# A change to a kernel

A Trainium2 kernel in raw Bass. Each change is traced through the code before it is run; then its result is given, and at the end why.

## The inputs

From the reference program:

~~~python
D_MODEL = 1024
BATCH = 1
SEQ = 512
DEPTH = 1
DEC_BATCH = 8
DEC_SEQ = 8
PAST_LEN = 4096
PAGE_SIZE = 128
N_META = 16
NORM_EPS = 1e-6
CONV_A_DIM = D_MODEL
CONV_A_W = 3
SSD_INNER = 2 * D_MODEL
SSD_HEADDIM = 64
SSD_HEADS = SSD_INNER // SSD_HEADDIM
SSD_STATE = 128
SSD_GROUPS = 4
SSD_HPG = SSD_HEADS // SSD_GROUPS
SSD_CONV_W = 4
SSD_CONV_DIM = SSD_INNER + 2 * SSD_GROUPS * SSD_STATE
SSD_CHUNK = 128
IN_DIM = 3 * CONV_A_DIM + SSD_INNER + SSD_CONV_DIM + SSD_HEADS + 2 * D_MODEL
PEER_HEADS = 8
N_KEYS = 128
N_EXPERTS = N_KEYS * N_KEYS
PEER_TOPK = 16
PEER_QDIM = 256
PEER_HALF = PEER_QDIM // 2
PEER_BLOCK = 256
kernel_name = 'hybrid_shortconv_ssd_peer_step'
_drawn_inputs = setup_inputs
def setup_inputs(seed: int = 0) -> dict:
    key = jax.random.key(seed)
    ks = jax.random.split(key, 32)
    f32 = jnp.float32
    nrm = lambda k, shape, scale: jax.random.normal(k, shape, f32) * scale
    dt_init = jnp.exp(jax.random.uniform(ks[10], (DEPTH, SSD_HEADS), f32, math.log(1e-3), math.log(1e-1)))
    return {
        'x_prompt': nrm(ks[0], (BATCH, SEQ, D_MODEL), 1.0),
        'x_sample': nrm(ks[1], (DEC_BATCH, DEC_SEQ, D_MODEL), 1.0),
        'state_conv_a': nrm(ks[2], (DEPTH, DEC_BATCH, CONV_A_W - 1, CONV_A_DIM), 1.0),
        'state_conv_ssd': nrm(ks[3], (DEPTH, DEC_BATCH, SSD_CONV_W - 1, SSD_CONV_DIM), 1.0),
        'state_ssm': nrm(ks[4], (DEPTH, DEC_BATCH, SSD_HEADS, SSD_HEADDIM, SSD_STATE), 0.1),
        'meta_tokens': nrm(ks[5], (N_META, D_MODEL), 1.0),
        'norm_mix_w': 1.0 + nrm(ks[6], (DEPTH, D_MODEL), 0.02),
        'w_in': nrm(ks[7], (DEPTH, D_MODEL, IN_DIM), D_MODEL ** -0.5),
        'conv_a_w': nrm(ks[8], (DEPTH, CONV_A_W, CONV_A_DIM), CONV_A_W ** -0.5),
        'w_a_out': nrm(ks[9], (DEPTH, CONV_A_DIM, D_MODEL), CONV_A_DIM ** -0.5),
        'ssd_conv_w': nrm(ks[11], (DEPTH, SSD_CONV_W, SSD_CONV_DIM), SSD_CONV_W ** -0.5),
        'ssd_conv_b': nrm(ks[12], (DEPTH, SSD_CONV_DIM), 0.01),
        'ssd_dt_bias': dt_init + jnp.log(-jnp.expm1(-dt_init)),
        'ssd_a_log': jnp.log(jax.random.uniform(ks[13], (DEPTH, SSD_HEADS), f32, 1.0, 16.0)),
        'ssd_d': 1.0 + nrm(ks[14], (DEPTH, SSD_HEADS), 0.1),
        'ssd_norm_w': 1.0 + nrm(ks[15], (DEPTH, SSD_INNER), 0.02),
        'w_ssd_out': nrm(ks[16], (DEPTH, SSD_INNER, D_MODEL), SSD_INNER ** -0.5),
        'w_o': nrm(ks[17], (DEPTH, D_MODEL, D_MODEL), D_MODEL ** -0.5),
        'norm_ffn_w': 1.0 + nrm(ks[18], (DEPTH, D_MODEL), 0.02),
        'peer_w_q': nrm(ks[19], (DEPTH, D_MODEL, PEER_HEADS * PEER_QDIM), D_MODEL ** -0.5),
        'peer_sub_keys': nrm(ks[20], (DEPTH, PEER_HEADS, 2, N_KEYS, PEER_HALF), PEER_HALF ** -0.5),
        'peer_u': nrm(ks[21], (DEPTH, N_EXPERTS, D_MODEL), D_MODEL ** -0.5),
        'peer_v': nrm(ks[22], (DEPTH, N_EXPERTS, D_MODEL), PEER_HEADS ** -0.5),
        'norm_final_w': 1.0 + nrm(ks[23], (D_MODEL,), 0.02),
    }
def setup_inputs(seed=0):
    import zlib
    import numpy as np
    out = dict(_drawn_inputs(seed))
    spreads = {}
    factors = {'ssd_conv_b': 3.666, 'ssd_norm_w': 8.775, 'norm_final_w': 24.361, 'norm_ffn_w': 12.853}
    for name, (base, spread) in spreads.items():
        noise = np.random.default_rng([zlib.crc32(name.encode()), seed]).standard_normal(out[name].shape)
        drawn = base * np.exp(spread * noise) if base else spread * noise
        out[name] = __import__('jax').numpy.asarray(drawn.astype(out[name].dtype))
    for name, factor in factors.items():
        out[name] = (out[name] * factor).astype(out[name].dtype)
    return out
~~~

## The kernel

This version passes the check below. Parts that the changes do not touch are left out, as marked.

~~~python
from contextlib import ExitStack
import concourse.bass as bass
from concourse import mybir
ALU = mybir.AluOpType
ACT = mybir.ActivationFunctionType
AX = mybir.AxisListType
F32 = mybir.dt.float32
F32R = mybir.dt.float32r
BF16 = mybir.dt.bfloat16
U32 = mybir.dt.uint32
P = 128
D = 1024
KT = D // P
N_META, SEQ = 16, 512
DEC_B, DEC_L = 8, 8
TP = N_META + SEQ
TS = DEC_B * DEC_L
T = TP + TS
HF = T // 2
HP = TP - HF
TK = T - N_META
HK = TK // 2
EPS = 1e-6
HEADS, HEADDIM, STATE = 32, 64, 128
GROUPS, HPG = 4, 8
GW = HPG * HEADDIM
XT = 2 * D // P
CT = XT + 2 * GROUPS
HA, HS = 2, 3
LA = HA + TP + DEC_B * (HA + DEC_L)
LS = HS + TP + DEC_B * (HS + DEC_L)
# ... lines 32 to 47 stand in the diff
U_DT = 0
U_PRE = U_DT + N_DT
# ... lines 50 to 55 left out
U_WQ = U_WO + N_WO
U_PEER = U_WQ + N_WQ
UNITS = U_PEER + 2 * NKEYS
PARKED = [*range(U_PRE, U_XBC), *range(U_PARK, U_GA)]
L_WO = U_SO + KT
L_SHIFT = U_WO - L_WO
TURN0 = 4
# ... lines 63 to 73 stand in the diff
        def at(name, off, shape, dt=F32):
            n = 4
            for s in shape[1:]:
                n *= s
            assert base + off + n <= end, (name, off + n, end - base)
            return nc.alloc_sbuf_tensor_at(name, shape, dt, offset=base + off)
        def sem(name):
            return ctx.enter_context(nc.semaphore(name))
        TW = 4 * T
        LSB, LAB = ((4 * w + 31) // 32 * 32 for w in (LS, LA))
        def stack(start):
            pos = [start]
            def put(name, shape, dt=F32):
                n = 4
                for s in shape[1:]:
                    n *= s
                r = at(name, pos[0], shape, dt)
                pos[0] += (n + 31) // 32 * 32
                return r
            return put, pos
        const, pos = stack(0)
        ident = const("ident", [P, P])
# ... lines 96 to 99 left out
        iota = const("iota", [P, P])
        ones_r = const("ones", [P, P], F32R)
        ones = ones_r[:].bitcast(F32)
# ... lines 103 to 108 stand in the diff
        news = const("news", [P, CT, 1 + DEC_B, HS])
        R_HT = pos[0]
        R_RING = R_HT + 2 * KT * TW
        R_XS = R_RING + (RAW + 4) * 4 * D
        R1 = R_XS + XT * TW
        R_TMP = R1 + 2 * KT * TW
        R_X = R_TMP + 18400
        R_MA = R_X + KT * TW
# ... lines 117 to 120 left out
        g_hi = at("g_hi", R_HT, [P, KT, TK], F32R)
        g_lo = at("g_lo", R_HT + KT * TW, [P, KT, TK], F32R)
        raw = at("raw", R_RING, [P, RAW, D])
        w_hi = at("w_hi", R_RING + RAW * 4 * D, [P, 2, D], F32R)
        w_lo = at("w_lo", R_RING + (RAW + 2) * 4 * D, [P, 2, D], F32R)
# ... lines 126 to 168 left out
        zb = [at(f"zb{i}", R_X + 4 * i * TW, [P, 4, TK]) for i in range(2)]
        n_lo = at("n_lo", R_HT, [P, XT, T], F32R)
        sqg = [at(f"sqg{i}", R_HT + (XT - 4 + i) * TW, [P, TK]) for i in range(4)]
        mt = [at(f"mt{i}", R_TMP + i * TW, [P, TK]) for i in range(2)]
# ... lines 173 to 179 stand in the diff
        top = tk("top", [P, 2 * PH, TOPK])
        topi = tk("topi", [P, 2 * PH, TOPK], U32)
        topf = tk("topf", [P, 2 * PH, TOPK])
        best = tk("best", [P, PH, TOPK])
        besti = tk("besti", [P, PH * TOPK], U32)
        bsel = tk("bsel", [P, 2, PH * TOPK], U32)
# ... lines 186 to 204 stand in the diff
        acck = [ps[:, 0:2, 0:HK], ps[:, 2:4, 0:HK]]
        ssp = ps[:, 4:6, 0:HF]
# ... lines 207 to 212 stand in the diff
        s_whi = sem("weights_hi")
        s_w = sem("weights_split")
        s_unit = sem("unit_used")
        s_accf = [sem("acc0_read"), sem("acc1_read")]
# ... lines 217 to 233 left out
        s_h = sem("normed_split")
# ... lines 235 to 275 left out
        s_sc = sem("scores_ready")
        s_scs = sem("scores_copied")
        s_be = sem("softmax_shifted")
        s_bx = sem("softmax_exp")
        s_pk = sem("picks_ready")
        s_pkT = sem("picks_turned")
        s_pks = sem("picks_copied")
# ... lines 283 to 293 stand in the diff
        s_x2 = sem("x_after_experts")
        s_yo = sem("y_ready")
        s_yd = [sem("y_stored0"), sem("y_stored1")]
        s_out = sem("states_stored")
        block = ctx.enter_context(nc.Block())
        def halves(a):
            return a.rearrange("p (a t) -> p a t", a=2)
# ... lines 301 to 304 left out
        def kept(a):
            return a[:, N_META:]
# ... lines 307 to 336 left out
        def _(pool):
            chain = [0]
            def link(ins):
                chain[0] += 1
                ins.then_inc(s_pc, 1)
                pool.wait_ge(s_pc, chain[0])
# ... lines 343 to 362 left out
            def split_unit(r, s, landed, used, hi_done):
                pool.wait_ge(ld[r], landed)
                if used is not None:
                    pool.wait_ge(s_unit, used)
                pool.sem_inc(s_wbeg, 1)
                pool.tensor_scalar(w_hi[:, s, :], raw[:, r, :], 1.0, 1.0, ALU.mult, ALU.mult).then_inc(s_whi, 1)
                pool.wait_ge(s_whi, hi_done)
                pool.tensor_tensor(w_lo[:, s, :], raw[:, r, :], w_hi[:, s, :].bitcast(F32), ALU.subtract)\
# ... lines 371 to 381 stand in the diff
            def unit(n, L, mov_hi, mov_lo, k0=0, start=True, stop=True, slot=None, par=None,
                     ks=(0, KT)):
                s = n % 2 if slot is None else slot
                par = L % 2 if par is None else par
                all_tokens = n is not None and n < U_GA and n not in PARKED[N_A:]
                a, w_ = (acc[par], HF) if all_tokens else (acck[par], HK)
                t0 = 0 if all_tokens or mov_hi.shape[2] == TK else N_META
                for k in range(*ks):
                    wh, wl = (w[:, s, k * P:(k + 1) * P] for w in (w_hi, w_lo))
                    for i, (w, m) in enumerate(((wh, mov_hi), (wh, mov_lo), (wl, mov_hi))):
                        for h in range(2):
                            last = mm(a[:, h, :], w, m[:, k0 + k, t0 + h * w_:t0 + (h + 1) * w_],
                                      start=start and k == 0 and i == 0, stop=stop and k == KT - 1 and i == 2)
                if ks[1] == KT:
                    last.then_inc(s_unit, 1)
            def part(n, k0, k1, mov=(h_hi, h_lo), L=None):
                L = n if L is None else L
                if k0 == 0:
                    if L >= 2:
                        pe.wait_ge(s_accf[L % 2], L // 2)
                    pe.wait_ge(s_w, n + 1)
# ... lines 403 to 578 left out
            two_tiles(U_WQ, U_WQ - L_SHIFT, (g_hi, g_lo), KT)
            for j in range(2, N_WQ):
                tile(U_WQ + j, U_WQ - L_SHIFT + j, g_hi, g_lo)
# ... lines 582 to 648 stand in the diff
        @block.scalar
        def _(act):
            chain = [0]
            def link(ins):
                chain[0] += 1
                ins.then_inc(s_ac, 1)
                act.wait_ge(s_ac, chain[0])
            def square(i, src):
# ... lines 657 to 663 left out
                act.activation(squares_of(i), src, ACT.Square).then_inc(s_sq, 1)
# ... lines 665 to 816 left out
            act.wait_ge(s_unit, U_AO)
# ... lines 818 to 820 left out
            for g in range(GROUPS):
                for j in range(4 * g, 4 * g + 4):
# ... lines 823 to 827 left out
                    act.activation(kept(n_hi[:, j, :]), hf[j % 2][:, 0:TK], ACT.Copy).then_inc(s_nhi, 1)
            for j in range(KT):
                act.wait_ge(s_mf, j + 1)
                act.activation(m_hi[:, j, :], ma[:, j, :], ACT.Copy).then_inc(s_mhi, 1)
            act.dma_start(x[:], xT).then_inc(s_xr, 16)
            for k in range(KT):
                act.wait_ge(s_x1, k + 1)
                square(KT + XT + k, kept(x[:, k, :]))
            deviation(1 + GROUPS)
# ... lines 837 to 906 stand in the diff
                act.dma_start(gbuf[:, hb].rearrange("p b i t -> p b (i t)"),
                              gate_dram[bass.ds(g * 2 + hb, 1)].rearrange("a p b i -> (a p) b i"))\
                    .then_inc(s_gl[hb], 16)
# ... lines 910 to 919 stand in the diff
                        hi_part(0, u, 0)
                if i in (2, 4):
                    act.wait_ge(s_p, 2 * i)
# ... lines 923 to 940 stand in the diff
            deviation(2 + GROUPS)
# ... lines 942 to 944 left out
            act.wait_ge(s_out, 48)
# ... lines 946 to 948 left out
        def _(dve):
            chain = [0]
            def link(ins):
                chain[0] += 1
                ins.then_inc(s_dc, 1)
                dve.wait_ge(s_dc, chain[0])
# ... lines 955 to 1133 left out
            for i in range(KT):
# ... lines 1135 to 1138 left out
                C, X, B = (cxb[i % 2][:, a, :] for a in range(3))
# ... lines 1140 to 1183 left out
            for j in range(KT):
                L = U_SO + j
# ... lines 1186 to 1192 left out
                tt_(m_lo[:, j, :], ma[:, j, :], m_hi[:, j, :].bitcast(F32), ALU.subtract).then_inc(s_m, 1)
            dve.wait_ge(s_xr, 16)
            def add_squares(r, k):
                a = KT * (r - GROUPS - 1) + k
                dve.wait_ge(s_sq, KT + XT + a + 1)
                if k == 1:
                    tt_(sqa[:, 0:TK], squares_of(0)[:, 0:TK], squares_of(1)[:, 0:TK], ALU.add).then_inc(s_sqa, 2)
                else:
                    dve.wait_ge(s_sqa, a)
                    tt_(sqa[:, 0:TK], sqa[:, 0:TK], squares_of(k % 2)[:, 0:TK], ALU.add).then_inc(s_sqa, 1)
            for j in range(KT):
                L = L_WO + j
                dve.wait_ge(s_unit, U_WO + j + 1)
                xj = halves(kept(x[:, j, :]))
                link(tt_(xj, xj, acck[L % 2], ALU.add))
                dve.sem_inc(s_accf[L % 2], 1)
                dve.sem_inc(s_x1, 1)
                if j >= 2:
                    add_squares(1 + GROUPS, j - 1)
            add_squares(1 + GROUPS, KT - 1)
# ... lines 1213 to 1306 stand in the diff
                        dve.wait_ge(s_al[u // 4], g * 16 + 16)
# ... lines 1308 to 1329 stand in the diff
                    add_squares(2 + GROUPS, u - 1)
            add_squares(2 + GROUPS, KT - 1)
            rsqrt(2 + GROUPS, 1.0 / D, KT + XT + 2)
# ... lines 1333 to 1338 left out
def inputs_of(x_prompt, x_sample, state_conv_a, state_conv_ssd, state_ssm, meta_tokens, norm_mix_w, w_in,
# ... lines 1340 to 1342 left out
    A = lambda a: np.asarray(a)
    tokens = np.concatenate([A(meta_tokens), A(x_prompt)[0], A(x_sample).reshape(TS, D)], 0)
    xT = np.ascontiguousarray(tokens.reshape(T, KT, P).transpose(2, 1, 0))
# ... lines 1346 to 1352 left out
    units = np.empty((UNITS, P, D), wi.dtype)
# ... lines 1354 to 1369 left out
    keys = np.ascontiguousarray(A(peer_sub_keys)[0].transpose(3, 0, 1, 2).reshape(P, 2 * PH, NKEYS))
    colp = lambda a: A(a).reshape(-1, P).T
    cols = np.ascontiguousarray(np.concatenate([
        colp(norm_mix_w), colp(norm_ffn_w), colp(norm_final_w),
        A(conv_a_w)[0].reshape(3, KT, P).transpose(2, 1, 0).reshape(P, 3 * KT),
        A(ssd_conv_w)[0].reshape(4, CT, P).transpose(2, 1, 0).reshape(P, 4 * CT),
        colp(ssd_conv_b), colp(ssd_norm_w), colp(np.repeat(A(ssd_d)[0], HEADDIM))], 1))
    heads = np.ascontiguousarray(np.stack([A(ssd_dt_bias)[0], A(ssd_a_log)[0]], 1))
# ... lines 1378 to 1384 stand in the diff
    import numpy as np
    y = yT.transpose(2, 1, 0).reshape(TK, D)
    conv = lambda a: np.ascontiguousarray(a.transpose(2, 3, 1, 0)).reshape(1, 1 + DEC_B, a.shape[3], -1)
# ... lines 1388 to 1405 left out
~~~

## The check

Each version is built for the chip and then run in the instruction-level simulator with its race detector on. The run must end, and the outputs must be finite and agree with the reference within bounds. A version can fail by a data race, a semaphore race, a deadlock, NaN or inf, wrong values, a read of memory that it has not written, or a refusal by the build. The simulator fills memory that was never written with NaN and refuses most reads of bytes that still belong to an earlier tile.

## Change 1, to the kernel above

~~~diff
--- before.py
+++ after.py
@@ -32,16 +32,25 @@
 CHUNKS = [(0, N_META)] + [(N_META + P * c, P) for c in range(SEQ // P)] + [(TP, TS)]
 NC = len(CHUNKS)
 PH, NKEYS, TOPK = 8, 128, 16
-TT = [(t, min(P, TK - t)) for t in range(0, TK, P)]
+NS = TS
+ND = TK - NS
+TT = [(ND, PH // 2)] + [(t, PH) for t in range(0, ND, P)]
 TB = 16
-NB = TK // TB
+NB = ND // TB
 GI = 8
 NG = NKEYS // GI
 LOWEST = -3.0e38
 NT = 8
 NQ = T // NT
-M_TOP = 8 * len(TT) + 4
+UT = [6, 12, 12, 12, 12]
+M_TILE = [sum(UT[:j]) for j in range(len(UT) + 1)]
+M_TOP = M_TILE[-1]
 M_GATE = M_TOP + 2 * NB
+HS_ = 4
+UG = 4
+N_PICK = PH // 2 * TOPK
+N_DOT0 = 12
+V_AT = (0, 2, 4, 6, 7)
 N_DT, N_XBC, N_A, N_Z, N_GB, N_GA, N_AO, N_SO, N_WO, N_WQ = 1, CT, 3 * KT, XT, KT, KT, KT, 2 * KT, KT, 2 * KT
 N_PARK = N_A + N_Z + N_GB
 N_PRE = 4
@@ -63,11 +72,27 @@
 RAW = 4
 COLS = dict(mix=0, ffn=8, fin=16, ca=24, cs=48, cb=144, sn=168, dd=184)
 NCOLS = 200
-def trunk(nc, xT, units, keys, cols, heads, hist_a, hist_s, ssm_in,
+def dots_of(b):
+    return range(N_DOT0 + 2 * b, min(N_DOT0 + 2 * b + 2, N_PICK))
+def sums_at(g, u):
+    if u not in V_AT:
+        return None
+    j = g * len(V_AT) + V_AT.index(u)
+    return j if j < N_PICK else None
+def gathers_after(m):
+    if m < M_TOP:
+        return range((m - 10) // 3, (m - 10) // 3 + UG) if m in (10, 22, 34, 46) else ()
+    if m < M_GATE - 10:
+        j = N_DOT0 + UG + m - M_TOP - 2
+        return (j,) if N_DOT0 + UG <= j < N_PICK + UG else ()
+    g, u = divmod(m - NKEYS + GI - 2, GI)
+    j = sums_at(g, u) if g >= 0 else None
+    return (j + N_PICK + UG,) if j is not None and j + UG < N_PICK else ()
+def trunk(nc, xT, units, keys, cols, heads, hist_a, hist_s, ssm_in, rows_u, rows_v,
           yT, new_a, new_s, ssm_p, ssm_s):
     gate_dram = nc.dram_tensor("gate_scratch", [2 * NG, P, NB, GI // 2 * TB], F32).ap()
     spill = nc.dram_tensor("parked_tiles", [N_PARK, P, T], F32).ap()
-    act_dram = nc.dram_tensor("activation_scratch", [NKEYS, P, TK], F32).ap()
+    act_dram = nc.dram_tensor("activation_scratch", [NKEYS, P, ND], F32).ap()
     base = ((nc.sbuf_base + 63) // 64) * 64
     end = nc.sbuf_usable_end
     with ExitStack() as ctx:
@@ -103,6 +128,7 @@
         fold = const("fold", [2 * HEADS, HEADS])
         col = const("col", [P, NCOLS])
         hd = const("hd", [HEADS, 4])
+        A_HIST = pos[0]
         hista = const("hista", [P, KT, DEC_B, HA])
         hists = const("hists", [P, CT, DEC_B, HS])
         newa = const("newa", [P, KT, 1 + DEC_B, HA])
@@ -173,7 +199,6 @@
         q = at("q", R_XS, [P, 2 * PH, TK])
         tk, tpos = stack(R1)
         sc = tk("sc", [P, 2 * PH, NKEYS])
-        sc2 = tk("sc2", [P, 2 * PH, NKEYS])
         cand = tk("cand", [P, PH, TOPK * TOPK])
         cand2 = tk("cand2", [P, PH, TOPK * TOPK])
         key_sb = tk("key_sb", [P, 2 * PH, NKEYS])
@@ -186,19 +211,33 @@
         bself = tk("bself", [P, 2, PH * TOPK])
         sm = tk("sm", [P, 2, PH])
         pick = tk("pick", [P, 3, PH * TOPK])
-        pickT = at("pickT", R_MA, [P, 3, TK])
-        oh_g = at("oh_g", R_XS, [P, 2, 3, TB, P], BF16)
-        oh_2 = at("oh_2", R_XS + 12 * TB * P, [P, 2, TB, P], BF16)
-        wpart = at("wpart", R_MA + 5 * TW, [P, 3, TK])
-        wb = tk("wb", [P, 3, P], BF16)
-        assert tpos[0] <= R_X
-        iota_b = at("iota_b", R_XS + 16 * TB * P, [P, P], BF16)
-        gt = at("gt", R_TMP, [P, 2, NKEYS, TB])
-        ge = [at(f"ge{i}", R_MA + 3 * TW + i * TW, [P, TK]) for i in range(2)]
-        p_hi = [at("p_hi0", R1, [P, GI, TK], F32R), at("p_hi1", R_HT, [P, GI, TK], F32R)]
-        p_lo = [at("p_lo0", R1 + GI * TW, [P, GI, TK], F32R), at("p_lo1", R_HT + GI * TW, [P, GI, TK], F32R)]
-        abuf = at("abuf", R_XS, [P, 2, GI // 2, TK])
-        gbuf = at("gbuf", R_XS + GI * TW, [P, 2, NB, GI // 2, TB])
+        R_GT = R1 + 2 * GI * ND * 4
+        R_UG = R_GT + 4 * NKEYS * TB
+        assert tpos[0] <= R_UG and R_UG + 3 * 4 * D <= R_X
+        late, lpos = stack(A_HIST)
+        e_hi0 = late("e_hi0", [P, D], F32R)
+        eid = late("eid", [P, N_PICK], U32)
+        pick0 = late("pick0", [P, N_PICK])
+        dots = late("dots", [P, N_PICK])
+        coef = late("coef", [P, N_PICK])
+        pairs = late("pairs", [P, NS])
+        assert lpos[0] <= R_HT
+        mid, mpos = stack(R_MA)
+        pickT = mid("pickT", [P, 3, ND])
+        ge = [mid(f"ge{i}", [P, ND]) for i in range(2)]
+        e_hi1 = mid("e_hi1", [P, D], F32R)
+        ug = [at(f"ug{i}", R_UG + i * 4 * D, [P, D]) for i in range(UG - 1)] + [mid("ug3", [P, D])]
+        g_pair = at("g_pair", R_UG, [P, KT, 2, NS])
+        osb = at("osb", R_UG, [P, D])
+        e_hi = [e_hi0[:], e_hi1[:], w_hi[:, 1, :], w_hi[:, 0, :]]
+        oh_g = at("oh_g", R_XS, [P, 2, TB, P])
+        oh_2 = at("oh_2", R_XS + 8 * TB * P, [P, 2, TB, P])
+        gt = at("gt", R_GT, [P, NKEYS, TB])
+        p_hi = [at("p_hi0", R1, [P, GI, ND], F32R), at("p_hi1", R_HT, [P, GI, ND], F32R)]
+        p_lo = [at("p_lo0", R1 + 4 * GI * ND, [P, GI, ND], F32R),
+                at("p_lo1", R_HT + 4 * GI * ND, [P, GI, ND], F32R)]
+        abuf = at("abuf", R_XS, [P, 2, GI // 2, ND])
+        gbuf = at("gbuf", R_XS + 4 * GI * ND, [P, 2, NB, GI // 2, TB])
         yo = [at(f"yo{i}", R_XS + i * TW, [P, TK]) for i in range(2)]
         ps = ctx.enter_context(nc.psum_tensor("ps", [P, 8, 512], F32))
         acc = [ps[:, 0:2, 0:HF], ps[:, 2:4, 0:HF]]
@@ -207,6 +246,10 @@
         inv = ps[:, 6:8, 0:HF]
         turned = ps[0:NQ, 7, 400:400 + NT]
         S3, S0, S1, S2 = (ps[:, 4 + i, :] for i in range(4))
+        accp = [ps[:, i, 0:ND] for i in range(2)]
+        h_rows = ps[:, 2:4, :]
+        acc_rows = ps[:, 4:6, :]
+        turned_rows = ps[:, 2, 0:KT * NS]
         pair_banks = [ps[:, 6:8, :], ps[:, 4:6, :]]
         ld = [sem(f"unit_loaded{i}") for i in range(RAW)]
         s_wbeg = sem("split_begun")
@@ -283,11 +326,21 @@
         s_oh = sem("one_hots_ready")
         s_gm = sem("gates_built")
         s_gt = sem("gates_copied")
-        s_gs = [sem("gates_stored0"), sem("gates_stored1")]
+        s_gs = sem("gates_stored")
         s_gl = [sem("gates_loaded0"), sem("gates_loaded1")]
         s_al = [sem("activations_loaded0"), sem("activations_loaded1")]
         s_as = [sem("activations_stored0"), sem("activations_stored1")]
         s_scf = sem("scores_read")
+        s_ehi = sem("expert_weights_hi")
+        s_gp = sem("sample_columns_ready")
+        s_hr = sem("sample_rows_ready")
+        s_eid = sem("expert_ids_ready")
+        s_ug = [sem(f"rows_gathered{i}") for i in range(UG)]
+        s_ud = sem("rows_read")
+        s_act = sem("dots_activated")
+        s_osb = sem("sample_outputs_copied")
+        s_ot = sem("sample_outputs_turned")
+        s_xs = sem("sample_outputs_added")
         s_pm = sem("expert_gated")
         s_phi = sem("expert_hi")
         s_p = sem("expert_split")
@@ -371,11 +424,28 @@
                     .then_inc(s_w, 1)
             for n in range(RAW):
                 split_unit(n, n % 2, 16, n - 1 if n >= 2 else None, n + 1)
-            with pool.Fori(1, UNITS // RAW) as i:
+            with pool.Fori(1, U_PEER // RAW) as i:
                 for r in range(RAW):
                     split_unit(r, r % 2, i * 16 + 16, i * RAW + r - 1, i * RAW + r + 1)
-            for n in range(UNITS // RAW * RAW, UNITS):
+            for n in range(U_PEER // RAW * RAW, U_PEER):
                 split_unit(n % RAW, n % 2, 16 * (n // RAW + 1), n - 1, n + 1)
+            def gather(j):
+                if j >= UG:
+                    pool.wait_ge(s_ud, j - UG + 1)
+                table, k = (rows_u, j) if j < N_PICK else (rows_v, j - N_PICK)
+                pool.indirect_dma_start(
+                    out=ug[j % UG][:], out_offset=None, in_=table,
+                    in_offset=bass.IndirectOffsetOnAxis(ap=eid[:, k:k + 1], axis=0)).then_inc(s_ug[j % UG], 16)
+            for m in range(2 * NKEYS):
+                n = U_PEER + m
+                pool.wait_ge(s_ehi, m + 1)
+                pool.wait_ge(s_unit, n - 1)
+                pool.tensor_tensor(w_lo[:, n % 2, :], raw[:, n % RAW, :], e_hi[m % HS_].bitcast(F32), ALU.subtract)\
+                    .then_inc(s_w, 1)
+                if m == 10:
+                    pool.wait_ge(s_eid, 1)
+                for j in gathers_after(m):
+                    gather(j)
         @block.tensor
         def _(pe):
             mm = pe.matmul
@@ -582,67 +652,85 @@
             pe.wait_ge(s_q, N_WQ)
             pe.wait_ge(s_key, 16)
             L0 = U_PEER - L_SHIFT
-            def unit_pair(m, half, mov):
-                for b in range(2):
-                    par = (L0 + b) % 2
-                    pe.wait_ge(s_w, U_PEER + b + 1 + m)
-                    pe.wait_ge(s_accf[par], (L0 + b) // 2 + half)
-                    unit(None, None, mov[0], mov[1], slot=(U_PEER + b) % 2, par=par)
-            def scores(tt):
-                t0, n = TT[tt]
+            def expert_unit(m, c, half, mov, t0):
+                par = (L0 + c) % 2
+                pe.wait_ge(s_w, U_PEER + 1 + m)
+                pe.wait_ge(s_accf[par], half)
+                hi, lo = e_hi[c], w_lo[:, (U_PEER + c) % 2, :]
+                for k in range(KT):
+                    for i, (w, x_) in enumerate(((hi, mov[0]), (hi, mov[1]), (lo, mov[0]))):
+                        last = mm(accp[par], w[:, k * P:(k + 1) * P], x_[:, k, t0:t0 + ND],
+                                  start=k == 0 and i == 0, stop=k == KT - 1 and i == 2)
+                last.then_inc(s_unit, 1)
+            def activations(m):
+                expert_unit(m, m % HS_, (L0 + m) // 2, (g_hi, g_lo), 0)
+            def scores(j):
+                t0, heads = TT[j]
                 for i in range(2 * PH):
-                    last = mm(ps[0:n, 4 + i // 4, i % 4 * P:(i % 4 + 1) * P], q[:, i, t0:t0 + n],
+                    r, p0, n = i, 0, P
+                    if heads < PH:
+                        r, p0, n = i % (2 * heads), i // (2 * heads) * NS, NS
+                    last = mm(ps[p0:p0 + n, 4 + r // 4, r % 4 * P:(r % 4 + 1) * P], q[:, i, t0:t0 + n],
                               key_sb[:, i, :], start=True, stop=True)
                 last.then_inc(s_sc, 1)
-            h_all = (g_hi, g_lo)
+            pe.wait_ge(s_gp, 1)
+            for k in range(KT):
+                last = pe.transpose(h_rows[:, k // 4, k % 4 * P:(k % 4 + 1) * P],
+                                    g_pair[:, k].rearrange("p a t -> p (a t)"), ident[:])
+            last.then_inc(s_hr, 1)
             scores(0)
-            for tt, (t0, n) in enumerate(TT):
-                unit_pair(8 * tt, 4 * tt, h_all)
-                if tt + 1 < len(TT):
-                    pe.wait_ge(s_scs, tt + 1)
-                    if tt:
-                        pe.wait_ge(s_pks, tt)
-                    scores(tt + 1)
-                with pe.Fori(0, 3) as j:
-                    unit_pair(j * 2 + (8 * tt + 2), j + (4 * tt + 1), h_all)
-                if tt + 1 < len(TT):
-                    pe.wait_ge(s_scs, tt + 2)
-                else:
-                    unit_pair(M_TOP - 4, M_TOP // 2 - 2, h_all)
-                pe.wait_ge(s_pk, tt + 1)
-                for i in range(3):
-                    last = pe.transpose(S0[:, i * P:i * P + n], pick[0:n, i, :], ident[0:n, 0:n])
-                last.then_inc(s_pkT, 1)
+            for j in range(len(TT)):
+                for m in range(M_TILE[j], M_TILE[j + 1]):
+                    if m == M_TILE[j] + 2 and j + 1 < len(TT):
+                        pe.wait_ge(s_scs, j + 1)
+                        if j > 1:
+                            pe.wait_ge(s_pks, j - 1)
+                        scores(j + 1)
+                    activations(m)
+                if j:
+                    if j + 1 < len(TT):
+                        pe.wait_ge(s_scs, j + 2)
+                    pe.wait_ge(s_pk, j + 1)
+                    for i in range(3):
+                        last = pe.transpose(S0[:, i * P:(i + 1) * P], pick[:, i, :], ident[:])
+                    last.then_inc(s_pkT, 1)
             def gates(b, par, first):
                 pe.wait_ge(s_oh, b + 1)
                 if not first:
                     pe.wait_ge(s_gt, b)
                 for j in range(TB):
-                    for i in range(3):
-                        last = mm(ps[:, 4 + j // 4, j % 4 * P:(j % 4 + 1) * P], oh_g[:, par, i, j, :],
-                                  oh_2[:, par, j, :], start=i == 0, stop=i == 2)
+                    last = mm(ps[:, 4 + j // 4, j % 4 * P:(j % 4 + 1) * P], oh_g[:, par, j, :], oh_2[:, par, j, :],
+                              start=True, stop=True)
                 last.then_inc(s_gm, 1)
-            unit_pair(M_TOP - 2, M_TOP // 2 - 1, h_all)
-            pe.wait_ge(s_pks, len(TT))
+            pe.wait_ge(s_pks, len(TT) - 1)
             for b in range(2):
                 gates(b, b, b == 0)
-                unit_pair(M_TOP + 2 * b, M_TOP // 2 + b, h_all)
+                for c in range(2):
+                    activations(M_TOP + 2 * b + c)
             with pe.Fori(1, NB // 2) as i:
                 for par in range(2):
                     gates(i * 2 + par, par, False)
-                    unit_pair(i * 4 + (M_TOP + 2 * par), i * 2 + (M_TOP // 2 + par), h_all)
-            for b in range(NB // 2 * 2, NB):
-                gates(b, b % 2, False)
-                unit_pair(M_TOP + 2 * b, M_TOP // 2 + b, h_all)
-            with pe.Fori(0, (NKEYS - M_GATE) // 2) as j:
-                unit_pair(j * 2 + M_GATE, j + M_GATE // 2, h_all)
+                    for c in range(2 * par, 2 * par + 2):
+                        expert_unit(i * 4 + (M_TOP + c), (M_TOP + c) % HS_, i * 2 + (L0 + M_TOP + c) // 2,
+                                    (g_hi, g_lo), 0)
+            for m in range(M_GATE, NKEYS):
+                activations(m)
             def outputs(g, par):
-                with pe.Fori(0, KT // 2) as j:
+                with pe.Fori(0, KT // HS_) as j:
                     pe.wait_ge(s_p, g * GI + GI)
-                    unit_pair(g * KT + j * 2 + NKEYS, g * (KT // 2) + j + NKEYS // 2, (p_hi[par], p_lo[par]))
-            with pe.Fori(0, NG // 2) as i:
+                    for c in range(HS_):
+                        expert_unit(g * KT + j * HS_ + (NKEYS + c), c, g * (KT // 2) + j * 2 + (L0 + NKEYS + c) // 2,
+                                    (p_hi[par], p_lo[par]), 0)
+            with pe.Fori(0, NG // 2 - 1) as i:
                 for par in range(2):
                     outputs(i * 2 + par, par)
+            pe.wait_ge(s_osb, 1)
+            for k in range(KT):
+                last = mm(turned_rows[:, k * NS:(k + 1) * NS], osb[:, k * P:(k + 1) * P], pairs[:],
+                          start=True, stop=True)
+            last.then_inc(s_ot, 1)
+            for par in range(2):
+                outputs(NG - 2 + par, par)
             added_squares(2 + GROUPS)
             turn(2 + GROUPS)
             spread_out(2 + GROUPS)
@@ -837,70 +925,85 @@
             hi_parts(1, g_hi)
             act.wait_ge(s_h, 2 * KT)
             act.dma_start(key_sb[:], keys).then_inc(s_key, 16)
+            def expert_hi(m, i=None, quads=1):
+                n = U_PEER + m
+                step = 0 if i is None else i * (4 * quads)
+                act.wait_ge(ld[n % RAW], 16 * (n // RAW + 1) + (step * 4 if i is not None else 0))
+                act.wait_ge(s_unit, n - HS_ + 1 + step)
+                act.activation(e_hi[m % HS_], raw[:, n % RAW, :], ACT.Copy).then_inc(s_ehi, 1)
             for j in range(N_WQ):
                 n, L = U_WQ + j, U_WQ - L_SHIFT + j
                 act.wait_ge(s_unit, n + 1)
                 link(act.activation(halves(q[:, j, :]), acck[L % 2], ACT.Copy))
                 act.sem_inc(s_accf[L % 2], 1)
                 act.sem_inc(s_q, 1)
+                if j == N_WQ - HS_:
+                    act.wait_ge(s_out, 48)
+                if j >= N_WQ - HS_:
+                    expert_hi(j - (N_WQ - HS_))
             L0 = U_PEER - L_SHIFT
             def gelu(m, half, b, first=False):
                 par = (L0 + b) % 2
                 if not first:
                     act.wait_ge(s_as[b], half * 16)
                 act.wait_ge(s_unit, U_PEER + 1 + m)
-                act.activation(halves(ge[b][:]), acck[par], ACT.Gelu).then_inc(s_accf[par], 1)
+                act.activation(ge[b][:], accp[par], ACT.Gelu).then_inc(s_accf[par], 1)
                 act.wait_ge(s_accf[par], (L0 + b) // 2 + 1 + half)
                 act.dma_start(act_dram[bass.ds(m, 1)].rearrange("a p t -> (a p) t"), ge[b][:])\
                     .then_inc(s_as[b], 16)
-            def scores_out(tt):
-                n = TT[tt][1]
-                act.wait_ge(s_sc, tt + 1)
-                if tt:
-                    act.wait_ge(s_scf, tt)
-                act.activation(sc[0:n].rearrange("p (a b) k -> p a (b k)", a=4), ps[0:n, 4:8, :], ACT.Copy)\
-                    .then_inc(s_scs, 1)
+            def activated(m):
+                gelu(m, m // 2, m % 2, m < 2)
+                expert_hi(m + HS_)
+            def scores_out(j):
+                nb = TT[j][1] // 2
+                act.wait_ge(s_sc, j + 1)
+                if j:
+                    act.wait_ge(s_scf, j)
+                act.activation(sc[:, 0:4 * nb].rearrange("p (a b) k -> p a (b k)", a=nb), ps[:, 4:4 + nb, :],
+                               ACT.Copy).then_inc(s_scs, 1)
             scores_out(0)
-            for tt, (t0, n) in enumerate(TT):
-                for m in range(8 * tt, 8 * tt + 8 if tt + 1 < len(TT) else M_TOP - 2):
-                    if m == 8 * tt + 3 and tt + 1 < len(TT):
-                        scores_out(tt + 1)
-                    if m == 8 * tt + 5:
-                        act.wait_ge(s_be, tt + 1)
-                        act.activation(best[0:n], best[0:n], ACT.Exp).then_inc(s_bx, 1)
-                    gelu(m, m // 2, m % 2, m < 2)
-                act.wait_ge(s_pkT, tt + 1)
-                act.activation(pickT[:, :, t0:t0 + n],
-                               S0[:, 0:3 * P].rearrange("p (a t) -> p a t", a=3)[:, :, 0:n], ACT.Copy)\
-                    .then_inc(s_pks, 1)
-            for m in range(M_TOP - 2, M_TOP):
-                gelu(m, m // 2, m % 2)
-            def gates_out(b, par, stored):
+            for j in range(len(TT)):
+                m0, n = M_TILE[j], UT[j]
+                heads = TT[j][1]
+                for m in range(m0, m0 + n):
+                    if m == m0 + n // 2 and j + 1 < len(TT):
+                        scores_out(j + 1)
+                    if m == m0 + 3 * n // 4 + 1:
+                        act.wait_ge(s_be, j + 1)
+                        act.activation(best[:, 0:heads], best[:, 0:heads], ACT.Exp).then_inc(s_bx, 1)
+                    activated(m)
+                if j:
+                    act.wait_ge(s_pkT, j)
+                    act.activation(pickT[:, :, TT[j][0]:TT[j][0] + P],
+                                   S0[:, 0:3 * P].rearrange("p (a t) -> p a t", a=3), ACT.Copy).then_inc(s_pks, 1)
+            def gates_out(b, stored):
                 act.wait_ge(s_gm, b + 1)
                 if stored is not None:
-                    act.wait_ge(s_gs[par], stored)
-                act.activation(gt[:, par].rearrange("p i t -> p t i"),
+                    act.wait_ge(s_gs, stored)
+                act.activation(gt[:].rearrange("p i t -> p t i"),
                                ps[:, 4:8, :].rearrange("p a (t i) -> p (a t) i", i=P),
                                ACT.Copy).then_inc(s_gt, 1)
                 act.wait_ge(s_gt, b + 1)
                 act.dma_start(gate_dram[:, :, bass.ds(b, 1)].rearrange("g p a i -> p g (a i)"),
-                              gt[:, par].rearrange("p (g i) t -> p g (i t)", g=2 * NG))\
-                    .then_inc(s_gs[par], 16)
+                              gt[:].rearrange("p (g i) t -> p g (i t)", g=2 * NG)).then_inc(s_gs, 16)
             for b in range(2):
-                gates_out(b, b, None)
+                gates_out(b, 16 * b if b else None)
                 for c in range(2):
-                    gelu(M_TOP + 2 * b + c, M_TOP // 2 + b, c)
-            with act.Fori(1, NB // 2) as i:
+                    activated(M_TOP + 2 * b + c)
+            with act.Fori(1, NB // 2 - 2) as i:
                 for par in range(2):
-                    gates_out(i * 2 + par, par, i * 16)
+                    gates_out(i * 2 + par, i * 32 + par * 16)
                     for c in range(2):
-                        gelu(i * 4 + (M_TOP + 2 * par + c), i * 2 + (M_TOP // 2 + par), c)
-            for b in range(NB // 2 * 2, NB):
-                gates_out(b, b % 2, 16 * (b // 2))
+                        m = M_TOP + 2 * par + c
+                        gelu(i * 4 + m, i * 2 + m // 2, c)
+                        expert_hi(m + HS_, i)
+            for b in range(NB - 4, NB):
+                gates_out(b, 16 * b)
+                if b == NB - 4:
+                    act.wait_ge(s_ud, N_PICK)
+                    act.activation(dots[:], dots[:], ACT.Gelu).then_inc(s_act, 1)
                 for c in range(2):
-                    gelu(M_TOP + 2 * b + c, M_TOP // 2 + b, c)
-            act.wait_ge(s_gs[0], 16 * ((NB + 1) // 2))
-            act.wait_ge(s_gs[1], 16 * (NB // 2))
+                    activated(M_TOP + 2 * b + c)
             def load_half(g, hb):
                 act.dma_start(abuf[:, hb], act_dram[bass.ds(g * GI + hb * (GI // 2), GI // 2)]
                               .rearrange("m p t -> p m t")).then_inc(s_al[hb], 16)
@@ -910,10 +1013,12 @@
             def hi_part(g, u, par):
                 act.wait_ge(s_pm, g * GI + u + 1)
                 act.activation(p_hi[par][:, u, :], abuf[:, u // 4, u % 4, :], ACT.Copy).then_inc(s_phi, 1)
-            for hb in range(2):
-                load_half(0, hb)
             for m in range(M_GATE, NKEYS):
-                gelu(m, m // 2, m % 2)
+                activated(m)
+                if m == M_GATE:
+                    act.wait_ge(s_gs, 16 * NB)
+                    for hb in range(2):
+                        load_half(0, hb)
                 i = m - M_GATE - 4
                 if 0 <= i < GI // 2:
                     for u in (2 * i, 2 * i + 1):
@@ -923,18 +1028,25 @@
                     load_half(1, i // 2 - 1)
             for b in range(2):
                 act.wait_ge(s_as[b], 16 * NKEYS // 2)
-            def group(g, par, load):
+            def group(g, par, load, i=None):
+                g0 = par if i is not None else g
                 for u in range(GI):
                     hi_part(g, u, par)
+                    expert_hi(NKEYS + (g0 - 1) * GI + u + HS_, i, 4)
                     if load and u % 4 == 3:
                         act.wait_ge(s_p, g * GI + u + 1)
                         load_half(g + 1, u // 4)
             group(1, 1, True)
             with act.Fori(1, NG // 2 - 1) as i:
-                group(i * 2, 0, True)
-                group(i * 2 + 1, 1, True)
+                group(i * 2, 0, True, i)
+                group(i * 2 + 1, 1, True, i)
+            act.wait_ge(s_ud, 2 * N_PICK)
+            act.activation(osb[:].rearrange("p (a t) -> p a t", a=2), acc_rows, ACT.Copy).then_inc(s_osb, 1)
             group(NG - 2, 0, True)
             group(NG - 1, 1, False)
+            for m in range(2 * NKEYS - HS_, 2 * NKEYS):
+                expert_hi(m)
+            act.wait_ge(s_xs, 1)
             for k in range(KT):
                 act.wait_ge(s_x2, GI * (NG - 1) + k + 1)
                 square(2 * KT + XT + k, kept(x[:, k, :]))
@@ -1213,94 +1325,121 @@
             rsqrt(1 + GROUPS, 1.0 / D, KT + XT + 1)
             dve.wait_ge(s_inv, 2 + GROUPS)
             normed(1, "ffn", g_lo, g_hi)
-            def top16(vals, idx, src, src2, rows):
+            sample_cols = (g_hi[:, :, ND:].bitcast(F32), g_lo[:, :, ND:].bitcast(F32))
+            dve.wait_ge(s_h, 2 * KT)
+            tt_(g_pair[:], *(a.unsqueeze(2).to_broadcast([P, KT, 2, NS]) for a in sample_cols), ALU.add)\
+                .then_inc(s_gp, 1)
+            dve.wait_ge(s_out, 48)
+            tt_(pairs[:], ident[:, 0:NS], ident[:, NS:2 * NS], ALU.add)
+            def top16(vals, idx, src, rows):
                 for i in range(rows):
                     last = dve.max(vals[:, i, 0:8], src[:, i, :])
                 link(last)
                 for i in range(rows):
                     dve.max_index(idx[:, i, 0:8], vals[:, i, 0:8], src[:, i, :])
-                    last = dve.match_replace(src2[:, i, :], vals[:, i, 0:8], src[:, i, :], LOWEST)
+                    last = dve.match_replace(src[:, i, :], vals[:, i, 0:8], src[:, i, :], LOWEST)
                 link(last)
                 for i in range(rows):
-                    last = dve.max(vals[:, i, 8:16], src2[:, i, :])
+                    last = dve.max(vals[:, i, 8:16], src[:, i, :])
                 link(last)
                 for i in range(rows):
-                    last = dve.max_index(idx[:, i, 8:16], vals[:, i, 8:16], src2[:, i, :])
+                    last = dve.max_index(idx[:, i, 8:16], vals[:, i, 8:16], src[:, i, :])
                 link(last)
-            def weight_parts(tt):
-                t0, n = TT[tt]
-                w = pickT[:, 2, t0:t0 + n]
-                dve.wait_ge(s_pks, tt + 1)
-                for i in range(3):
-                    b, f = wb[:, i, 0:n], wpart[:, i, t0:t0 + n]
-                    link(dve.tensor_copy(b, w))
-                    link(dve.tensor_copy(f, b))
-                    if i < 2:
-                        link(tt_(w, w, f, ALU.subtract))
-            for tt, (t0, n) in enumerate(TT):
-                dve.wait_ge(s_scs, tt + 1)
-                top16(top[0:n], topi[0:n], sc[0:n], sc2[0:n], 2 * PH)
+            def row_dot(j):
+                dve.wait_ge(s_ug[j % UG], 16 * (j // UG + 1))
+                rows = ug[j % UG][:].rearrange("p (a t) -> p a t", a=2)
+                dve.tensor_tensor_reduce(rows, rows, h_rows, 1.0, 0.0, ALU.mult, ALU.add, dots[:, j:j + 1])\
+                    .then_inc(s_ud, 1)
+            def row_sum(k):
+                j = N_PICK + k
+                dve.wait_ge(s_ug[j % UG], 16 * (j // UG + 1))
+                rows = ug[j % UG][:].rearrange("p (a t) -> p a t", a=2)
+                if k:
+                    dve.wait_ge(s_ud, j)
+                    stt(acc_rows, rows, coef[:, k:k + 1], acc_rows, ALU.mult, ALU.add).then_inc(s_ud, 1)
+                else:
+                    ts_(acc_rows, rows, coef[:, 0:1], None, ALU.mult).then_inc(s_ud, 1)
+            for j, (t0, heads) in enumerate(TT):
+                rows, np_ = 2 * heads, heads * TOPK
+                dve.wait_ge(s_scs, j + 1)
+                top16(top, topi, sc, rows)
                 dve.sem_inc(s_scf, 1)
-                if tt:
-                    weight_parts(tt - 1)
-                pair = top[0:n].rearrange("p (h i) k -> p h i k", i=2)
-                shape = [n, PH, TOPK, TOPK]
-                link(tt_(cand[0:n].rearrange("p h (j k) -> p h j k", j=TOPK),
+                pair = top[:, 0:rows].rearrange("p (h i) k -> p h i k", i=2)
+                shape = [P, heads, TOPK, TOPK]
+                link(tt_(cand[:, 0:heads].rearrange("p h (j k) -> p h j k", j=TOPK),
                          pair[:, :, 0, :].unsqueeze(3).to_broadcast(shape),
                          pair[:, :, 1, :].unsqueeze(2).to_broadcast(shape), ALU.add))
-                top16(best[0:n], besti[0:n].rearrange("p (h k) -> p h k", h=PH), cand[0:n], cand2[0:n], PH)
-                link(dve.tensor_copy(sm[0:n, 0, :], best[0:n, :, 0]))
-                tt_(best[0:n], best[0:n], sm[0:n, 0, :].unsqueeze(2).to_broadcast([n, PH, TOPK]),
+                top16(best, besti[:].rearrange("p (h k) -> p h k", h=PH), cand, heads)
+                link(dve.tensor_copy(sm[:, 0, 0:heads], best[:, 0:heads, 0]))
+                tt_(best[:, 0:heads], best[:, 0:heads], sm[:, 0, 0:heads].unsqueeze(2).to_broadcast([P, heads, TOPK]),
                     ALU.subtract).then_inc(s_be, 1)
-                ts_(bsel[0:n, 0, :], besti[0:n], 4, None, ALU.logical_shift_right)
-                ts_(bsel[0:n, 1, :], besti[0:n], 15, None, ALU.bitwise_and)
-                link(dve.tensor_copy(topf[0:n], topi[0:n]))
-                link(dve.tensor_copy(bself[0:n], bsel[0:n]))
-                keyf = topf[0:n].rearrange("p (h i) k -> p h i k", i=2)
+                ts_(bsel[:, 0, 0:np_], besti[:, 0:np_], 4, None, ALU.logical_shift_right)
+                ts_(bsel[:, 1, 0:np_], besti[:, 0:np_], 15, None, ALU.bitwise_and)
+                link(dve.tensor_copy(topf[:, 0:rows], topi[:, 0:rows]))
+                link(dve.tensor_copy(bself[:, :, 0:np_], bsel[:, :, 0:np_]))
+                keyf = topf[:, 0:rows].rearrange("p (h i) k -> p h i k", i=2)
                 for i, eq in enumerate((cand, cand2)):
-                    e3 = eq[0:n].rearrange("p h (k j) -> p (h k) j", j=TOPK)
-                    tt_(e3, bself[0:n, i, :].unsqueeze(2).to_broadcast([n, PH * TOPK, TOPK]),
-                        iota[0:n, 0:TOPK].unsqueeze(1).to_broadcast([n, PH * TOPK, TOPK]), ALU.is_equal)\
+                    e3 = eq[:, 0:heads].rearrange("p h (k j) -> p (h k) j", j=TOPK)
+                    tt_(e3, bself[:, i, 0:np_].unsqueeze(2).to_broadcast([P, np_, TOPK]),
+                        iota[:, 0:TOPK].unsqueeze(1).to_broadcast([P, np_, TOPK]), ALU.is_equal)\
                         .then_inc(s_dc, 1)
                     chain[0] += 1
                 dve.wait_ge(s_dc, chain[0])
                 for i, eq in enumerate((cand, cand2)):
-                    e4 = eq[0:n].rearrange("p h (k j) -> p h k j", j=TOPK)
+                    e4 = eq[:, 0:heads].rearrange("p h (k j) -> p h k j", j=TOPK)
                     tt_(e4, e4, keyf[:, :, i, :].unsqueeze(2).to_broadcast(shape), ALU.mult).then_inc(s_dc, 1)
                     chain[0] += 1
                 dve.wait_ge(s_dc, chain[0])
-                if tt:
-                    dve.wait_ge(s_pkT, tt)
+                if j > 1:
+                    dve.wait_ge(s_pkT, j - 1)
                 for i, eq in enumerate((cand, cand2)):
-                    dve.tensor_reduce(pick[0:n, i, :], eq[0:n].rearrange("p h (k j) -> p (h k) j", j=TOPK),
-                                      AX.X, ALU.add)
-                dve.wait_ge(s_bx, tt + 1)
-                link(dve.tensor_reduce(sm[0:n, 0, :], best[0:n], AX.X, ALU.add))
-                link(dve.reciprocal(sm[0:n, 1, :], sm[0:n, 0, :]))
-                tt_(pick[0:n, 2, :].rearrange("p (h k) -> p h k", h=PH), best[0:n],
-                    sm[0:n, 1, :].unsqueeze(2).to_broadcast([n, PH, TOPK]), ALU.mult).then_inc(s_pk, 1)
-            def one_hots(b, par, first, t):
-                if not first:
+                    last = dve.tensor_reduce(pick[:, i, 0:np_],
+                                             eq[:, 0:heads].rearrange("p h (k j) -> p (h k) j", j=TOPK), AX.X, ALU.add)
+                dve.wait_ge(s_bx, j + 1)
+                link(dve.tensor_reduce(sm[:, 0, 0:heads], best[:, 0:heads], AX.X, ALU.add))
+                link(dve.reciprocal(sm[:, 1, 0:heads], sm[:, 0, 0:heads]))
+                link(tt_(pick[:, 2, 0:np_].rearrange("p (h k) -> p h k", h=heads), best[:, 0:heads],
+                         sm[:, 1, 0:heads].unsqueeze(2).to_broadcast([P, heads, TOPK]), ALU.mult))
+                dve.sem_inc(s_pk, 1)
+                if j == 0:
+                    dve.tensor_copy(pick0[:], pick[:, 2, 0:np_])
+                    link(stt(coef[:], pick[:, 0, 0:np_], float(NKEYS), pick[:, 1, 0:np_], ALU.mult, ALU.add))
+                    dve.tensor_copy(eid[:], coef[:]).then_inc(s_eid, 1)
+                    dve.wait_ge(s_hr, 1)
+                    dve.wait_ge(s_eid, 1)
+                elif j < 4:
+                    for d in range(UG * (j - 1), UG * j):
+                        row_dot(d)
+            def one_hots(b, par):
+                if b >= 2:
                     dve.wait_ge(s_gm, b - 1)
-                tt_(oh_2[:, par], iota_b[:].unsqueeze(1).to_broadcast([P, TB, P]),
-                    pickT[:, 1, t(0, TB)].unsqueeze(2).to_broadcast([P, TB, P]), ALU.is_equal)
+                t0 = b * TB
+                tt_(oh_2[:, par], iota[:].unsqueeze(1).to_broadcast([P, TB, P]),
+                    pickT[:, 1, t0:t0 + TB].unsqueeze(2).to_broadcast([P, TB, P]), ALU.is_equal)
                 for j in range(TB):
-                    for i in range(3):
-                        last = ts_(oh_g[:, par, i, j, :], iota_b[:], pickT[:, 0, t(j, 1)], wpart[:, i, t(j, 1)],
-                                   ALU.is_equal, ALU.mult)
+                    t = slice(t0 + j, t0 + j + 1)
+                    last = ts_(oh_g[:, par, j, :], iota[:], pickT[:, 0, t], pickT[:, 2, t], ALU.is_equal, ALU.mult)
                 last.then_inc(s_oh, 1)
-            dve.wait_ge(s_pks, len(TT))
-            weight_parts(len(TT) - 1)
-            link(dve.tensor_copy(iota_b[:], iota[:]))
-            for b in range(2):
-                one_hots(b, b, True, lambda j, w: slice(b * TB + j, b * TB + j + w))
-            with dve.Fori(1, NB // 2) as i:
-                for par in range(2):
-                    one_hots(i * 2 + par, par, False, lambda j, w: bass.ds(i * 2 * TB + (par * TB + j), w))
-            for b in range(NB // 2 * 2, NB):
-                one_hots(b, b % 2, False, lambda j, w: slice(b * TB + j, b * TB + j + w))
+            dve.wait_ge(s_pks, len(TT) - 1)
+            one_hots(0, 0)
+            for b in range(NB):
+                if b + 1 < NB:
+                    one_hots(b + 1, (b + 1) % 2)
+                for d in dots_of(b):
+                    row_dot(d)
+            dve.wait_ge(s_act, 1)
+            link(tt_(coef[:], dots[:], pick0[:], ALU.mult))
+            dve.wait_ge(s_gt, NB)
             L0 = U_PEER - L_SHIFT + NKEYS
-            def group(g, par, add):
+            def add_tile(g, u):
+                p_ = (L0 + u) % 2
+                dve.wait_ge(s_unit, g * KT + (U_PEER + NKEYS + u + 1))
+                xu = x[:, u, N_META:N_META + ND]
+                tt_(xu, xu, accp[p_], ALU.add).then_inc(s_x2, 1)
+                dve.wait_ge(s_x2, g * KT + u + 1)
+                dve.sem_inc(s_accf[p_], 1)
+            for g in range(NG):
+                par = g % 2
                 for u in range(GI):
                     a = abuf[:, u // 4, u % 4, :]
                     if u % 4 == 0:
@@ -1308,22 +1447,17 @@
                         dve.wait_ge(s_gl[u // 4], g * 16 + 16)
                     v = a.rearrange("p (n t) -> p n t", t=TB)
                     tt_(v, v, gbuf[:, u // 4, :, u % 4, :], ALU.mult).then_inc(s_pm, 1)
+                    k = sums_at(g, u)
+                    if k is not None:
+                        row_sum(k)
                     dve.wait_ge(s_phi, g * GI + u + 1)
                     tt_(p_lo[par][:, u, :], a, p_hi[par][:, u, :].bitcast(F32), ALU.subtract).then_inc(s_p, 1)
-                    if add:
+                    if g:
                         add_tile(g - 1, u)
-            def add_tile(g, u):
-                p_ = (L0 + u) % 2
-                dve.wait_ge(s_unit, g * KT + (U_PEER + NKEYS + u + 1))
-                xu = halves(kept(x[:, u, :]))
-                tt_(xu, xu, acck[p_], ALU.add).then_inc(s_x2, 1)
-                dve.wait_ge(s_x2, g * KT + u + 1)
-                dve.sem_inc(s_accf[p_], 1)
-            group(0, 0, False)
-            group(1, 1, True)
-            with dve.Fori(1, NG // 2) as i:
-                group(i * 2, 0, True)
-                group(i * 2 + 1, 1, True)
+                    if g == NG - 1 and u == 0:
+                        dve.wait_ge(s_ot, 1)
+                        xk = x[:, :, T - NS:]
+                        tt_(xk, xk, turned_rows.rearrange("p (k t) -> p k t", k=KT), ALU.add).then_inc(s_xs, 1)
             for u in range(KT):
                 add_tile(NG - 1, u)
                 if u >= 2:
@@ -1378,7 +1512,8 @@
     hist = lambda a, n: np.ascontiguousarray(A(a)[0].reshape(DEC_B, -1, n, P).transpose(3, 2, 0, 1))
     ssm = np.ascontiguousarray(A(state_ssm)[0].reshape(DEC_B, GROUPS, GW, STATE).transpose(3, 1, 0, 2))
     return dict(xT=xT, units=units, keys=keys, cols=cols, heads=heads, hist_a=hist(state_conv_a, KT),
-                hist_s=hist(state_conv_ssd, CT), ssm_in=ssm)
+                hist_s=hist(state_conv_ssd, CT), ssm_in=ssm,
+                rows_u=A(peer_u)[0], rows_v=A(peer_v)[0])
 OUTS = dict(yT=(P, KT, TK), new_a=(P, KT, 1 + DEC_B, HA), new_s=(P, CT, 1 + DEC_B, HS),
             ssm_p=(P, GROUPS, GW), ssm_s=(P, GROUPS, DEC_B, GW))
 def outputs_of(yT, new_a, new_s, ssm_p, ssm_s):
~~~

### Trace

1. Hunks in order.
   - Constants: TT, NB, UT/M_TILE, HS_=4, UG=4 and the gather schedule helpers.
   - `trunk` gains `rows_u`, `rows_v`; `act_dram` shrinks to ND.
   - Layout: `late` at A_HIST, `mid` at R_MA, `ug`, `g_pair`, `osb`, four `e_hi`, single F32 `gt`, `oh_g`, `oh_2`.
   - PSUM: `accp` in banks 0/1, `h_rows` in 2-3, `acc_rows` in 4-5, `turned_rows` in 2.
   - New semaphores, and `s_gs` becomes one.
   - Pool: the hi split leaves it for expert units; gathers are added.
   - PE: `expert_unit`, row transposes, turned rows.
   - ACT: `expert_hi`, new tile and gate loops, `osb`.
   - DVE: in-place `top16`, `row_dot`, `row_sum`, unrolled groups.
   - Host: two row tables.

2. Numbers. TK=576, ND=512, NB=32, TT=[(512,4),(0,8),(128,8),(256,8),(384,8)], M_TOP=54, M_GATE=118. The N_ counts add to 129, which gives U_PEER=129 if each is laid out once (lines 50 to 55 are left out). L_SHIFT=8, so L0=121.

3. Space.
   - `late`: 4096+5*256=5376 against hista 512 + hists 2304 + newa 576 + news 2592 = 5984. It fits before R_HT.
   - `tk`: four buffers of 8192, plus 3072+1024+2048+64+1536=7744, gives 40512; R_UG-R1=32768+8192=40960. It fits. R_UG+12288 is 53248 past R1, and R_X is 56288 past.
   - `mid`: 6144+4096+4096+4096=18432, under the 8*TW=18944 that `wpart` reached before.
   - R_XS: `oh_g`+`oh_2`=32768 and `abuf`+`gbuf`=32768, under 16*TW=37888.

4. Does bank 1 collide at the handover? `accp[1]` is bank 1, formerly half of `acck[0]`. Unit m=0 has par (121)%2=1 and waits `s_accf[1]>=60`, which covers only L=119, while L=120 used banks 0-1. The preceding `pe.wait_ge(s_q, N_WQ)` covers ACT's copy of L=120 too. Closed; it also frees banks 2-3 for `h_rows`.

5. Accumulator counts. m=54+4i+c passes `i*2+(175+c)//2`; i=1,c=0 gives L=179, need 89, passed 2+87=89. Outputs g=0,c=0 give L=249, need 124, passed 124; c=1 gives 125 for par 0, as needed. The moving operand is 512 fp32 columns, one bank.

6. Hi buffers. `expert_hi` waits `s_unit >= n-3`, so unit n-4 is done before its slot is rewritten. m=2 takes `w_hi[:,1]`: unit 127 used it, and the wait is 128, met. m=3 takes `w_hi[:,0]`: unit 128, wait 129, met. `w_lo` waits n-1, so n-2 is done. Pool waits `s_ehi`, then increments `s_w`, on which PE waits, so PE is after both writers. In ACT loops i adds 4i units and 16i to `ld`, right for four slots; in the groups 16i units add 64i. Coverage: 0-3 in WQ, 4-131 by `activated` and ACT's gate loop, 132-251 by groups 1-15, 252-255 after them. Complete.

7. Raw loader and `s_wbeg`. Expert units no longer increment `s_wbeg` or `s_whi`. Any waiters of theirs outside the Pool split would be in lines left out, so nothing is concluded. The issuer of `s_out` is left out as well; ACT and DVE now wait 48 on it earlier.

8. Score tile 0. i=0..15 maps to r=i%8, p0=i//8*64: banks 4-5, both partition halves, all 128 rows of `sc[:,0:8]` written. Each matmul is a complete group, so a later `first_mm` clears bits, not data, as the Trainium skill's PSUM page states. Picks go to S0 (bank 5) after `s_scs >= j+2`; `scores(j+1)` waits `s_pks >= j-1`. For j=2 that is tile 1's pick copy. Closed.

9. In-place `match_replace(src, ..., src)`. `max_index` reads src just before, without a link. This is write after read on one engine; the Vector page says the next op starts after the pipe empties, and its stale cases are reads after writes. The second `max` follows `link(last)`. ACT refills `sc` only after `s_scf`. No failure shown.

10. Gather slots, first trips. m=10 gathers 0-3, 22: 4-7, 34: 8-11, 46: 12-15; m=56..107 gathers m-40, i.e. 16..67. Each j>=4 waits `s_ud >= j-3`, so row j-4 was read, and one gather per slot semaphore is in flight. Could gather 0 overwrite `g_pair` (ug0) while PE reads it? Pool at m=10 waited `s_unit >= U_PEER+9`, and those units follow the transposes on PE. Closed.

11. Gather deadlock? At m=22 Pool waits for dot 0, at the end of DVE tile 1, which needs `s_bx 2`: ACT at m=16, whose units are split. At m=56+2b the gather waits dot 12+2b, issued after `one_hots(b+1)` waiting `s_gm >= b`; gates b-1 precede unit 56+2b. At b=28 ACT waits 64 dots: dot 63 is at b=25, gather 63 at m=103, its `e_hi` from the ACT loop's `expert_hi` at m=99. No cycle.

12. Value rows. m=122 gathers 68 and waits `s_ud 65`, `row_sum(0)` at DVE (0,0). That needs the loads ACT issues after activated(118), which already ran `expert_hi(122)`. m=132 waits sum 6 at (1,2): it needs phi for (1,1), behind `expert_hi(132)`, which needs unit 128, and `add_tile(0,1)`, unit 129; both were split before. In general sum (g,u) needs units up to 119+8g+u, below m=122+8g+u. Sum 63 is at g=12,u=6, before ACT's `s_ud 128` after group 13. No cycle.

13. PSUM on DVE. `row_dot` has one PSUM input (`h_rows`), `row_sum` one (`acc_rows`), fp32 out, so the one-PSUM-input rule holds. `acc_rows` starts after `s_gt >= 32`, when gate banks have been read, and each later sum waits `s_ud >= 64+k` for its predecessor. PE is then in banks 0-1. `turned_rows` follows `s_osb`, after all 128 rows; DVE reads after `s_ot`.

14. Values. `eid=pick[:, 0]*128+pick[:, 1]` is exact in fp32. Halves of the partitions carry heads 0-3 and 4-7; `pairs` (two identities added) sums them. h columns are k*128+p, matching xT. x[:, u, 16:528] and x[:, :, 528:] split prompt and sample. Two pointer scalars in `oh_g` are both fp32.

15. Late aliasing. `p_hi1`/`p_lo1` lie over `g_hi`/`g_lo`; group 1 follows `s_as` for all 128 units. `gt` is single and waits 16*b. `abuf` over the one-hots waits `s_gs 512`. `osb` over ug0 follows the last read. ACT's last squares follow `s_xs`. Closed.

16. Weighing. No printed line gives a fault. The riskiest new access is bank 1 at the first expert unit, closed by `pe.wait_ge(s_q, N_WQ)`; next, the gather into `g_pair`'s bytes, closed by Pool's `s_unit` wait. What remains is unseen: `s_wbeg`, the placement of the `s_out` stores, and the builder's view of the new vector reduce. The forecast is a pass.

Verdict before the run: it passes the check (chance of passing: 75 in 100).

### Result

The version passed the check. It also gave the right result on a Trainium2 chip.

## Why change 1 passed

A near version deadlocked:

~~~text
DeadlockException: Deadlock detected!
simulate(): machine quiescent with 6 timeline(s) still parked — deadlock:
  Core 0: PL waits for DVE, DVE waits for PL.
  The program has branches, so an instruction said to be still to come may never run.
  Core 0: PL is stuck at I-981 (RegisterMove, just before kernel.py:436): rows_read (Sem206) is 66 and must be >= 67. DVE I-16621 (TensorScalarPtr, kernel.py:1359) would add 1, but comes 1 instruction after I-16620, where DVE is stuck; 61 more instructions would add to it.
[cut]
~~~

From that version to this one:

~~~diff
--- before.py
+++ after.py
@@ -83,5 +83,5 @@
     if m < M_TOP:
         return range((m - 10) // 3, (m - 10) // 3 + UG) if m in (10, 22, 34, 46) else ()
-    if m < M_GATE - 12:
+    if m < M_GATE - 10:
         j = N_DOT0 + UG + m - M_TOP - 2
         return (j,) if N_DOT0 + UG <= j < N_PICK + UG else ()
~~~

The easiest place to break is the hand-over from the second branch to the third in `gathers_after`. Every row DVE reads needs one gather, and later gathers wait for those reads.

With M_TOP=54 and M_GATE=118, `if m < M_GATE - 10:` runs to m=107. `j = N_DOT0 + UG + m - M_TOP - 2` equals m-40, so m=56..107 issue gathers 16..67. The next branch issues its first gather, 68, at m=122. No number is skipped.

The near version's `M_GATE - 12` stops at m=105, gather 65, so 66 and 67 are never issued. DVE finishes 64 dots and sums 0 and 1: `rows_read` is 66, as the message prints. Sum 2 then waits on `s_ug[66 % 4]` for 16*17=272, while the 16 gathers issued into slot 2 give 256. The message does not print this wait; it is the likely content of I-16620.

Pool issues 68 and 69, then stops at `pool.wait_ge(s_ud, j - UG + 1)` for j=70, which needs 67. I-16621 would be sum 2, and the "61 more instructions" are sums 3 to 63.

The rule comes from code and message: a slot's next gather waits for the row four earlier, so a missing gather stops both engines.

The trace in hindsight. The forecast was right. Step 10 decided it with "m=56..107 gathers m-40, i.e. 16..67", and step 12 took the chain on from 68; the closing step ranked bank 1 as riskiest instead.

Step 3, "the 8*TW=18944 that `wpart` reached": `wpart` ended at 5*2368+6912=18752; 18432 still lies below it. Step 9, "the next op starts after the pipe empties": the Vector page adds that an op that is not held starts earlier, so that sentence alone does not close the in-place `match_replace`. Step 12, "sum (g,u) needs units up to 119+8g+u": this is one too low for (0,2), which follows `s_phi` for (0,1); ACT issues that copy only after `activated(122)`, so unit 122 is needed and not 121. It is still below m=124, so the conclusion of no cycle stands.

Steps 2 and 7 rested on left-out lines (unit layout, any `s_wbeg` and `s_whi` waiters, the issuer of `s_out`). The simulator pass settles those for the check; the separate correct chip result shows no harm in that run.

To carry over. When a producer's schedule is split into index ranges by hand, list the first and last item of each range and check that they join without a gap, since a later item's wait can depend on a skipped one.
